# A change to a kernel

A Trainium2 kernel in raw Bass. Each change is traced through the code before it is run; then its result is given, and at the end why.

## The inputs

From the reference program:

~~~python
D_MODEL = 1024
BATCH = 1
SEQ = 256
DEPTH = 1
DEC_BATCH = 8
DEC_SEQ = 1
PAST_LEN = 1024
PAGE_SIZE = 128
HEAD_DIM = 64
A_HEADS = 8
A_WIDTH = A_HEADS * HEAD_DIM
A_DECAY_RANK = 64
A_ICLR_RANK = 64
A_GATE_RANK = 128
A_GN_EPS = 64e-5
B_HEADS = 8
B_KV_HEADS = 2
B_GROUP = B_HEADS // B_KV_HEADS
B_WIDTH = B_HEADS * HEAD_DIM
KV_WIDTH = B_KV_HEADS * HEAD_DIM
CMP_BLOCK = 32
CMP_HIDDEN = 128
SEL_BLOCK = 64
SEL_RATIO = SEL_BLOCK // CMP_BLOCK
TOP_N = 16
WINDOW = 512
Q_BLOCK = 128
FORCE_SCORE = 1e4
N_BUCKETS = 32
MAX_EXACT = N_BUCKETS // 2
MAX_DISTANCE = 1024
N_EXPERTS = 32
TOP_K = 4
D_FF = 1024
SWIGLU_ALPHA = 1.702
SWIGLU_LIMIT = 7.0
MOE_CHUNK = 128
NORM_EPS = 1e-6
NEG_INF = -1e30
A_COLS = (A_WIDTH, A_WIDTH, A_WIDTH, A_DECAY_RANK, A_ICLR_RANK, A_GATE_RANK)
A_PROJ = 3 * A_WIDTH + A_DECAY_RANK + A_ICLR_RANK + A_GATE_RANK
B_PROJ = B_WIDTH + 6 * KV_WIDTH + 3 * B_HEADS
GATE_PROJ = 2 * D_MODEL
MIX_COLS = (A_PROJ, B_PROJ, GATE_PROJ)
~~~

The reference program's inputs, by name, type and shape:

~~~text
x_prompt: float32 [1, 256, 1024]
x_sample: float32 [8, 1, 1024]
cache_cmp_kv: float32 [1, 80, 128, 2, 2, 64]
cache_sel_kv: float32 [1, 80, 128, 2, 2, 64]
state_win_kv: float32 [1, 8, 512, 2, 2, 64]
state_rwkv: float32 [1, 8, 8, 64, 64]
state_rwkv_shift: float32 [1, 8, 1792]
page_table: int32 [8, 8]
norm_attn: float32 [1, 1024]
w_in: float32 [1, 1024, 5144]
mu_shift: float32 [1, 1792]
w0: float32 [1, 512]
w_decay_up: float32 [1, 64, 512]
a0: float32 [1, 512]
w_iclr_up: float32 [1, 64, 512]
w_gate_up: float32 [1, 128, 512]
k_k: float32 [1, 512]
k_a: float32 [1, 512]
r_k: float32 [1, 8, 64]
ln_x_w: float32 [1, 512]
ln_x_b: float32 [1, 512]
pe_cmp_k: float32 [1, 32, 64]
pe_cmp_v: float32 [1, 32, 64]
w_cmp_k1: float32 [1, 2048, 128]
w_cmp_k2: float32 [1, 128, 64]
w_cmp_v1: float32 [1, 2048, 128]
w_cmp_v2: float32 [1, 128, 64]
rel_bias: float32 [32, 8]
w_br_a: float32 [1, 512, 1024]
w_br_b: float32 [1, 512, 1024]
w_out: float32 [1, 1024, 1024]
norm_ffn: float32 [1, 1024]
w_router: float32 [1, 1024, 32]
b_router: float32 [1, 32]
w_up: float32 [1, 32, 1024, 2048]
b_up: float32 [1, 32, 2048]
w_down: float32 [1, 32, 1024, 1024]
b_down: float32 [1, 32, 1024]
norm_final: float32 [1024]
~~~

## The kernel

This version passes the check below. Parts that the changes do not touch are left out, as marked.

~~~python
import math
from contextlib import ExitStack
import numpy as np
import concourse.bass as bass
from concourse import mybir
F32 = mybir.dt.float32
BF16 = mybir.dt.bfloat16
I32 = mybir.dt.int32
U32 = mybir.dt.uint32
ALU = mybir.AluOpType
ACT = mybir.ActivationFunctionType
AX = mybir.AxisListType.X
P = 128
D = 1024
KD = D // P
TP, TS = 256, 8
T = TP + TS
TILES = [(0, P), (P, P), (TP, TS)]
# ... lines 19 to 24 left out
NORM_EPS, GN_EPS = 1e-6, 64e-5
NPAGE, PAGE, NB = 8, 128, 8
PAST = NPAGE * PAGE
NEG = -1e30
SCALE = HD ** -0.5
NEXP, TOPK, FF = 32, 4, 1024
# ... lines 31 to 33 left out
SLOTS = 64
MORE = 16
# ... lines 36 to 42 left out
NPRM = _r
# ... lines 44 to 78 left out
def build(nc, a, o, scratch):
    ctx = ExitStack()
    with ctx:
        stage_sems = []
        def sem(name, lasting=False):
            s = nc.alloc_semaphore(name)
            if not lasting:
                stage_sems.append(s)
            return s
# ... lines 88 to 91 left out
        def sb(stack, name, shape, dt=F32, side=None):
            return stack.enter_context(nc.sbuf_tensor(name, shape, dt, side=side))
        def at(name, shape, place, dt=F32):
            return nc.alloc_sbuf_tensor_at(name, shape, dt, offset=place)
        class Signal:
            def __init__(self, name, lasting=False):
                self.sem, self.n = sem(name, lasting), 0
        def stepper(eng, chain):
            def step(ins, signal=None):
                s = signal or chain
                s.n += 1
                ins.then_inc(s.sem, 1)
                eng.wait_ge(s.sem, s.n)
            return step
        act_chain, dve_chain, pool_chain = (Signal(n + "_step", lasting=True) for n in ("act", "dve", "pool"))
        psum = ctx.enter_context(nc.psum_tensor("bank", [P, 8, 512], F32))
# ... lines 108 to 112 left out
        gain = sb(ctx, "ffn_gain", [P, D])
        R = {}
        after = P
# ... lines 116 to 140 left out
        def slot_of(k):
            return pairs[k // 2][:, k % 2, :]
# ... lines 143 to 176 left out
        def cmp_weights(sp, dst, late, done, paced=False):
# ... lines 178 to 218 left out
        def project(ps, ar, q, wc, av, br, vt, ktt, r, k, v):
            with nc.Block() as block, ExitStack() as st:
                hT = C["hT"]
                w = sb(st, "w_group", [P, 3, KD, 256])
                rows = sb(st, "prm_rows", [NPRM, P])
                ss = sb(st, "square_sums", [P, 3])
# ... lines 225 to 245 left out
                sq, ms, root, xn_ok = sem("squares"), sem("mean_squares"), sem("roots"), sem("xn_ready")
# ... lines 247 to 300 left out
                def _(act):
# ... lines 302 to 309 left out
                    def squares(i, t):
                        n = TILES[t][1]
                        sq_tmp = flat(br)[:, 0:D] if i % 2 == 0 else flat(br)[:, D:2 * D]
                        act.wait_ge(x_in[t], 16)
                        if i == 2:
                            act.wait_ge(sq, 1)
                        nc.scalar.activation(sq_tmp[0:n], x[0:n, t, :], ACT.Square, accum_out=ss[0:n, t:t + 1]).then_inc(sq, 1)
                    def rooted(i, t):
                        n = TILES[t][1]
                        act.wait_ge(ms, i + 1)
                        nc.scalar.activation(ss[0:n, t:t + 1], ss[0:n, t:t + 1], ACT.Sqrt).then_inc(root, 1)
# ... lines 321 to 376 left out
                def _(dve):
# ... lines 378 to 380 left out
                    def mean(i, t):
                        n = TILES[t][1]
                        dve.wait_ge(sq, i + 1)
                        ts_(ss[0:n, t:t + 1], ss[0:n, t:t + 1], 1.0 / D, NORM_EPS, ALU.mult, ALU.add).then_inc(ms, 1)
                    def scaled(i, t):
                        n = TILES[t][1]
                        dve.wait_ge(root, i + 1)
                        step(nc.vector.reciprocal(ss[0:n, t:t + 1], ss[0:n, t:t + 1]))
                        ts_(x[0:n, t, :], x[0:n, t, :], ss[0:n, t:t + 1], None, ALU.mult).then_inc(xn_ok, 1)
# ... lines 390 to 470 left out
                def _(pe):
# ... lines 472 to 533 left out
                    for i in range(6):
                        t0, n = TILES[i // 2]
# ... lines 536 to 566 left out
        def rwkv_chunks(ar, q, bk, wc, av, br, vt, ktt, r, v):
            with nc.Block() as block, ExitStack() as st:
                L, X, Y, AK, RK = (sb(st, "m_" + n, [P, 16, HD]) for n in ("L", "X", "Y", "AK", "RK"))
# ... lines 570 to 576 left out
                n, half = TS * 8, HD // 2
                sS, vec, val, s_in, wkv_out = (C[z] for z in ("sS", "vec", "val", "s_in", "wkv_out"))
                m_c, m_a, m_b = sem("at_bt_done"), sem("bt_rows_done"), sem("kt_rows_done")
                l_ok, y_ok, x_ok, rb_ok, ak_ok, rk_ok = (Signal("m_%s_ready" % z) for z in ("L", "Y", "X", "RB", "AK", "RK"))
# ... lines 581 to 584 left out
                nd, ne, sd, s_ok = sem("add_done"), sem("add_ready"), sem("step_done"), Signal("state_ready")
# ... lines 586 to 592 left out
                def _(sp):
                    heads = lambda t: t.rearrange("b (h d) -> (b h) d", h=8)
                    rows = lambda t, i: t.rearrange("b h i j -> (b h) (i j)")[:, half * HD * i:half * HD * (i + 1)]
# ... lines 596 to 646 left out
                def _(dve):
# ... lines 648 to 650 left out
                    pair = lambda b, j: psum[:, b:b + 2, :].rearrange("p a (m c f) -> p (a m) c f", m=4, c=2)[:, :, j, :]
# ... lines 652 to 706 left out
                def _(pe):
# ... lines 708 to 775 left out
                    def added(lo, lh, rh, start, ok):
# ... lines 777 to 801 left out
                    for c in range(1, 4):
# ... lines 803 to 807 left out
                        for m in range(4):
                            for gs in halves_of:
                                lo = HD * (4 * (c % 2) + m)
# ... lines 811 to 814 left out
                        for m in range(4):
                            for gs in halves_of:
                                lo = HD * (4 * (c % 2) + m)
# ... lines 818 to 829 left out
        def attend():
            with ExitStack() as st:
                sel = sb(st, "sel_rows", [P, NB, 2, 4, 256])
                rows = sb(st, "sel_row_ids", [P, 16], U32)
# ... lines 834 to 849 left out
        def compress(sel, rows, qg, yb, B0, B1, gtok, bin_):
            with nc.Block() as block, ExitStack() as st:
# ... lines 852 to 861 left out
                n_h, half = TS * 8, HD // 2
# ... lines 863 to 865 left out
                eps = sb(st, "gn_eps", [P, 1])
                sqr, aff, eps_ok = (sem("gn_" + z) for z in ("squares", "affine", "eps"))
# ... lines 868 to 896 left out
                    b = scratch["bias"].tensor
# ... lines 898 to 926 left out
                def _(act):
# ... lines 928 to 956 left out
                    for kv in range(2):
                        for g in range(2):
                            nc.scalar.activation(gl[:, kv, g, :], banks[4 + 2 * kv + g][:, 0:T], ACT.Gelu_apprx_tanh,
                                                 bias=peb[:, kv:kv + 1]).then_inc(gl_ok, 1)
# ... lines 961 to 1109 left out
        def attend_prompt(sel, rows, qg, yb, B0, B1, gtok, sc_, sel_in, bin_):
            with nc.Block() as block, ExitStack() as st:
# ... lines 1112 to 1130 left out
                def _(sp):
# ... lines 1132 to 1136 left out
                    sp.dma_start(sc_["bias"], bass.AP(scratch["bias"].tensor, ZERO, [[0, 16], [NX, 8], [1, PAST + 1]])).then_inc(sc_["in"], 16)
                    sp.wait_ge(cin, 16)
                @block.gpsimd
                def _(pool):
# ... lines 1141 to 1150 left out
                    for s in range(NB):
                        pool.wait_ge(mtd, s + 1)
                        for c in range(2):
                            pool.indirect_dma_start(sel[:, s, c].rearrange("p r n -> p (r n)"), None, src,
                                                    bass.IndirectOffsetOnAxis(ap=rows[:, 2 * s + c:2 * s + c + 1], axis=0)).then_inc(sel_in[s], 16)
                @block.scalar
                def _(act):
                    def gate(t):
                        act.wait_ge(mtd, t + 1)
                        nc.scalar.activation(gT[:, t, :], gate_bank(t)[:, 0:T], ACT.Tanh, scale=0.5).then_inc(mte, 1)
# ... lines 1161 to 1165 left out
                    for i, (h, tt) in enumerate(units):
                        nk = P * (tt + 1)
                        act.wait_ge(se_, i + 1)
                        for br in range(2):
                            ins = nc.scalar.activation(s_sb[:, i % 2, br, 0:nk], s_sb[:, i % 2, br, 0:nk], ACT.Exp,
                                                       bias=mx[:, i, br:br + 1], accum_out=den[:, i, br:br + 1])
# ... lines 1172 to 1177 left out
                        nc.scalar.activation(pTs[:, i % 2, 0:2 * nk], banks[2 + i % 2][:, 0:2 * nk], ACT.Copy).then_inc(te, 1)
                    gate(tile_beside[15])
                @block.vector
                def _(dve):
# ... lines 1182 to 1207 left out
                    def scores(i):
                        h, tt = units[i]
                        nk = P * (tt + 1)
                        bias = (B0, B1)[tt][:, h, ::-1][:, None, :].to_broadcast([P, 2, nk])
# ... lines 1212 to 1242 left out
                def _(pe):
# ... lines 1244 to 1314 left out
                    for i in range(16):
                        lo, n = (0, KD) if i < 8 else (KD // 2 * (i % 2), KD // 2)
# ... lines 1317 to 1323 left out
        def attend_samples(sel, qg, yb, B1, sc_, sel_in, br_in):
            with nc.Block() as block, ExitStack() as st:
                Q, bias, const, c_in = (sc_[z] for z in ("Q", "bias", "const", "in"))
# ... lines 1327 to 1336 left out
                ss, sw, PTc = b1[:, 0:PAST + 1], b1[:, PAST + 1:PAST + 514], b1[:, PAST + 514:PAST + 514 + P]
# ... lines 1338 to 1351 left out
                sexp, ptd, pte_a, pte_d, pv, y_ok, yt, ybt, ybe = (
                    sem("s_" + n) for n in ("exp", "p_turned", "pT_act", "pT_dve", "pv", "y_ready", "y_turned", "yb_turned", "yb_ready"))
# ... lines 1354 to 1372 left out
                def _(act):
# ... lines 1374 to 1377 left out
                    for u in by_act:
# ... lines 1379 to 1382 left out
                        if u == 5:
                            act.wait_ge(cx, 1)
                            nc.scalar.activation(sc[:], sc[:], ACT.Exp, bias=mx[:, 0:1], accum_out=den[:, 0:1]).then_inc(cexp, 1)
                    act.wait_ge(sx, 1)
                    nc.scalar.activation(ss, ss, ACT.Exp, bias=mx[:, 1:2], accum_out=den[:, 1:2]).then_inc(sexp, 1)
                    act.wait_ge(sx, 2)
                    nc.scalar.activation(sw, sw, ACT.Exp, bias=mx[:, 2:3], accum_out=den[:, 2:3]).then_inc(sexp, 1)
# ... lines 1390 to 1396 left out
                def _(dve):
# ... lines 1398 to 1466 left out
                    nc.vector.reduce_sum(y[:], parts.rearrange("p a d -> p d a"), axis=AX).then_inc(y_ok, 1)
                @block.tensor
                def _(pe):
# ... lines 1470 to 1473 left out
                    mmul(banks[0][:, 2 * P:2 * P + 24], one_b, sc_["gtok"][0:TS, 2, :], start=True, stop=True).then_inc(own_d, 1)
# ... lines 1475 to 1555 left out
                    pe.wait_ge(y_ok, 1)
# ... lines 1557 to 1559 left out
        def merge(sel, br_in):
            with nc.Block() as block, ExitStack() as st:
# ... lines 1562 to 1606 left out
                def _(act):
                    nc.scalar.activation(root_w[:], ident[:, 0:1], ACT.Sqrt)
                    for m in range(KD):
                        act.wait_ge(od, m + 1)
                        nc.scalar.activation(xT[:, m, :], banks[m % 2][:, 0:T], ACT.Copy, scale=0.5).then_inc(oe, 1)
                    act.wait_ge(partd, 1)
                    nc.scalar.activation(part[:, 0, :], banks[2][:, 0:T], ACT.Copy).then_inc(part_a, 1)
# ... lines 1614 to 1674 left out
        B, S = {}, {}
# ... lines 1676 to 1693 left out
        def route(st):
# ... lines 1695 to 1698 left out
            ss, top_d = sb(st, "ffn_ss", [P, 3]), sb(st, "top_below", [P, 3, TOPK])
# ... lines 1700 to 1720 left out
            ms, root, h_ok, td, te, lgd, rkd = (sem("rt_" + n) for n in (
                "ms", "root", "h_ready", "turned", "x_ready", "logits", "ranks"))
            more_ok, more_tab, more_rows = (sem("rt_more_" + n) for n in ("cells", "table", "rows"))
            own_ok, first_d, first_ok = (sem("rt_first_" + n) for n in ("pick", "summed", "rows"))
# ... lines 1725 to 1729 left out
            def act_routes(act):
                act.wait_ge(ms, 2)
                nc.scalar.activation(ss[:], ss[:], ACT.Sqrt).then_inc(root, 1)
                nc.scalar.activation(warm[:], ident[:, 0:1], ACT.Exp)
                def rows_out(i):
                    t, n, cols = i // 2, TILES[i // 2][1], slice(512 * (i % 2), 512 * (i % 2) + 512)
                    act.wait_ge(td, i + 1)
                    nc.scalar.activation(x[0:n, t, cols], row_banks[i][0:n, :], ACT.Copy).then_inc(te, 1)
                    if i == 0:
                        act.wait_ge(rst_ok, 1)
                    nc.scalar.activation(h[0:n, t, cols], row_banks[i][0:n, :], ACT.Copy, scale=ss[0:n, t:t + 1]).then_inc(h_ok, 1)
                    if i % 2:
                        t0 = TILES[t][0]
                        act.wait_ge(h_ok, i + 1)
                        act.dma_start(scratch["h"][t0:t0 + n, :], h[0:n, t, :]).then_inc(S["rows_stored"], 16)
# ... lines 1745 to 1751 left out
                nc.scalar.activation(B["x0"], banks[4], ACT.Copy).then_inc(first_ok, 1)
            def dve_routes(dve):
# ... lines 1754 to 1761 left out
                ts_(ss[:, 0:2], means(0, 2, P), NORM_EPS, None, ALU.add).then_inc(ms, 1)
                ts_(ss[0:TS, 2:3], means(2, 3, TS), NORM_EPS, None, ALU.add).then_inc(ms, 1)
                dve.wait_ge(root, 1)
                nc.vector.reciprocal(ss[:], ss[:]).then_inc(rst_ok, 1)
# ... lines 1766 to 1800 left out
                dve.wait_ge(S["x_turned"], 1)
# ... lines 1802 to 1856 left out
            def pool_routes_more(pool):
                pool.wait_ge(more_rows, 1)
            def pe_routes_more(pe):
# ... lines 1860 to 1866 left out
            def pe_routes(pe):
# ... lines 1868 to 1874 left out
                for i in range(6):
                    t0, n = TILES[i // 2]
# ... lines 1877 to 1907 left out
                mm.then_inc(S["x_turned"], 1)
# ... lines 1909 to 1917 left out
        def expert_tiles(B, S, st, sp_routes, pool_routes, act_routes, dve_routes, pe_routes, gains, dve_routes_more, pool_routes_more, pe_routes_more):
            early_banks = ((2, 7), (2, 4), (0, 2), (0, 3), (1, 5), (1, 6))
            late_banks = ((2, 4), (2, 2), (0, 3), (0, 5), (1, 0), (1, 1))
            LATE = 16
            linear_ok = sem("ex_linear_ready")
            root_in = sb(st, "root_table", [P, 1])
            names = ("w", "x_in", "x_turned", "xT", "up", "g", "lin", "sig", "l", "h", "h_turned", "hT", "down", "y_ready", "comb", "idx", "pick", "tw", "back", "added")
            w_in, x_in, x_turned, xT_ready, up_done, g_ready, lin_ready, sig_ready, l_ok, h_ready, h_turned, hT_ready, \
# ... lines 1926 to 1944 stand in the diff
                    sp_routes(sp)
                    def up(e, wait, parts=range(4), first_free=False):
                        for q in parts:
                            if first_free and q == 0:
                                sp.wait_ge(S["up_used"], 1)
                            elif wait and q < 3:
                                sp.wait_ge(S["up_used"], 3 * (e - 1) + q + 1)
                            elif wait:
                                sp.wait_ge(S["up_done"], e)
                            sp.dma_start(pairs[q][:],
                                         a["w_up"][0][bass.ds(e, 1), 256 * q:256 * q + 256, :].rearrange("e (p c) n -> (e p) c n", c=2)
                                         ).then_inc(ring_in[2 * q], 16)
                    def down(e, half, wait):
                        for j in range(2):
                            slot = 8 + 4 * half + 2 * j
                            if wait and j < 1:
                                sp.wait_ge(S["down_used"], 1 * (e - 2) + j + 1)
                            elif wait:
                                sp.wait_ge(S["down_done"], e - 1)
                            sp.dma_start(pairs[slot // 2][:],
                                         a["w_down"][0][bass.ds(e, 1), 512 * j:512 * j + 512, :].rearrange("e (p b c) n -> (e p) b (c n)", b=2, c=2)
                                         ).then_inc(ring_in[slot], 16)
                    up(1, True, (1, 2, 3))
                    up(2, True, first_free=True)
# ... lines 1969 to 1978 stand in the diff
                        for k in range(8):
# ... lines 1980 to 1989 stand in the diff
                    sp.wait_ge(win_copied, 16)
                    sp.wait_ge(outs.sem, outs.n)
                @block.gpsimd
                def _(pool):
                    step = stepper(pool, pool_chain)
                    last_row = pool.to_reg(2 * T - 1)
                    def gather(e, n, wait):
                        if wait:
                            pool.wait_ge(S["x_in"], 16 * (e - 1))
                        nc.gpsimd.tensor_copy(B["si"][:], src_row[:, bass.ds(e, 1)]).then_inc(S["idx"], 1)
                        pool.wait_ge(S["idx"], n)
                        if wait:
                            pool.wait_ge(S["x_turned"], e)
                        pool.nop(nofuse=True)
                        pool.indirect_dma_start(B["xg"][:], None, halves(scratch["h"]), bass.IndirectOffsetOnAxis(ap=B["si"][:, 0:1], axis=0),
                                                bounds_check=last_row, oob_is_err=False).then_inc(S["x_in"], 16)
                    pool_routes(pool)
# ... lines 2007 to 2013 stand in the diff
                        pool.wait_ge(idx, c + 1)
                        if not first:
                            pool.wait_ge(x_turned, c)
                        pool.nop(nofuse=True)
# ... lines 2018 to 2025 stand in the diff
                    def turned_h(e):
                        act.wait_ge(S["h_turned"], e + 1)
                        nc.scalar.activation(B["hT"][:].rearrange("p a b -> p (a b)"), banks[7][:], ACT.Copy).then_inc(S["hT_ready"], 1)
                    def sigmoid(e):
                        act.wait_ge(S["g_ready"], e + 1)
                        nc.scalar.activation(B["sig"][:], B["g"][:], ACT.Sigmoid, scale=1.702).then_inc(S["sig_ready"], 1)
                    def rows(e, wait):
                        act.wait_ge(S["down_done"], e + 1)
                        if wait:
                            act.wait_ge(S["comb"], 3 * e)
                        nc.scalar.activation(B["y"][:], banks[4][:], ACT.Copy).then_inc(S["y_ready"], 1)
                    sigmoid(0)
                    turned_h(0)
                    sigmoid(1)
                    rows(0, False)
                    with act.Fori(2, LATE) as e:
                        turned_h(e - 1)
                        sigmoid(e)
# ... lines 2044 to 2056 stand in the diff
                        nc.scalar.activation(B["sig"][:], B["g"][:], ACT.Sigmoid, scale=1.702).then_inc(sig_ready, 1)
                        act.wait_ge(h_turned, c + 1)
                        copy(B["hT"][:].rearrange("p a b -> p (a b)"), banks[7]).then_inc(hT_ready, 1)
# ... lines 2060 to 2079 stand in the diff
                    dve_routes(dve)
                    def gained_x(e):
                        dve.wait_ge(S["x_turned"], e + 1)
                        gains(banks[6])
                    def back(e):
                        nc.vector.tensor_copy(B["tw"][:], slot_tw[:, bass.ds(e, 1), :].rearrange("p c j -> p (c j)")).then_inc(S["tw_read"], 1)
                        dve.wait_ge(S["tw_read"], e + 1)
                        nc.vector.tensor_scalar(B["back"][:], B["iota"][:], B["tw"][:, 0:1], B["tw"][:, 1:2], ALU.is_equal, ALU.mult).then_inc(S["back_ready"], 1)
                    def adds(e, wait, to):
                        if wait:
                            dve.wait_ge(S["added"], 6 * e)
                        for i, (t, bank) in enumerate(to):
                            n = TILES[t][1]
                            dve.wait_ge(S["comb"], 3 * e + i // 2 + 1)
                            dst = x[0:n, t, 512 * (i % 2):512 * (i % 2) + 512]
                            nc.vector.tensor_tensor(dst, banks[bank][0:n, :], dst, ALU.add).then_inc(S["added"], 1)
                    def pick_upper(e):
                        nc.vector.tensor_copy(B["pick_up"][:], B["pick"][:, bass.ds(e, 1)].to_broadcast([2 * NEXP, SLOTS])).then_inc(S["pick_up"], 1)
# ... lines 2098 to 2104 stand in the diff
                        dve.wait_ge(S["g_ready"], e + 1)
                        dve.wait_ge(S["u_read"], e + 1)
                        nc.vector.scalar_tensor_tensor(lin[:], lin[:], 1.0, g[:], ALU.add, ALU.mult).then_inc(linear_ok, 1)
# ... lines 2108 to 2114 stand in the diff
                    gained_x(1)
                    tile(1)
                    gained_x(2)
                    pick_lower(1)
                    adds(0, False, early_banks)
                    back(1)
# ... lines 2121 to 2147 stand in the diff
                        nc.vector.tensor_copy(B["pick_up"][:], B["pick"][:, bass.ds(e, 1)].to_broadcast([2 * NEXP, SLOTS])).then_inc(pick_ok, 1)
                        dve.wait_ge(x_turned, c + 1)
                        for k in range(2):
# ... lines 2151 to 2165 left out
                        nc.vector.tensor_scalar(B["back"][:], B["iota"][:], B["tw"][:, 0:1], B["tw"][:, 1:2], ALU.is_equal, ALU.mult).then_inc(back_ok, 1)
                        dve.wait_ge(comb_ok, c + 1)
                        for i, (t, bank) in enumerate(sums):
                            n = TILES[t][1]
                            dst = x[0:n, t, 512 * (i % 2):512 * (i % 2) + 512]
# ... lines 2171 to 2197 stand in the diff
                    def turn_x(e, back=False):
                        pe.wait_ge(S["x_in"], 16 * e)
                        if back:
                            pe.wait_ge(S["added"], 6 * (e - 2))
                        for k in range(4):
                            mm = nc.tensor.transpose(banks[6][:, P * k:P * k + P], B["xg"][:, 256 * (k // 2):256 * (k // 2) + 256].rearrange("s (p c) -> s c p", c=2)[:, k % 2, :], ident)
                        mm.then_inc(S["x_turned"], 1)
                    def turn_h(e):
                        pe.wait_ge(S["h_ready"], e + 1)
                        for k in range(4):
                            mm = nc.tensor.transpose(banks[7][:, P * k:P * k + P], B["h"][:].rearrange("s (p c) -> s c p", c=4)[:, k, :], ident)
                        mm.then_inc(S["h_turned"], 1)
                    def comb(e, wait, to, read=None):
                        pe.wait_ge(S["y_ready"], e + 1)
                        pe.wait_ge(S["back_ready"], e + 1)
                        if wait:
                            pe.wait_ge(S["added"], 6 * e)
                        for i, (t, bank) in enumerate(to):
                            if bank == 0:
                                pe.wait_ge(S["u_read"], read)
                            hs = slice(SLOTS * (i % 2), SLOTS * (i % 2) + SLOTS)
                            mm = mmul(banks[bank], B["back"][hs, P * t:P * t + P], B["y"][hs, :], start=True, stop=True)
                            if i % 2:
                                mm.then_inc(S["comb"], 1)
                    def up(e, wait, back, late=False, first_pair=None, e_ninth=False):
                        if late:
                            pe.wait_ge(S["added"], 6 * (e - 1))
# ... lines 2225 to 2227 left out
                        for n in (0, 2, 1, 3):
                            lo, es = SLOTS * (n % 2), slice(NEXP * (n // 2), NEXP * (n // 2) + NEXP)
                            mmul(banks[n // 2][lo:lo + SLOTS, :], B["pick_up"][es, :], B["bias"][es, 512 * n:512 * n + 512], start=True, stop=False)
                        pe.wait_ge(S["xT_ready"], e + 1)
                        for k in range(KD):
                            if back and k == 2:
                                comb(e - 2, back > 1, early_banks)
                            if back and k == 4:
                                pe.wait_ge(S["added"], 6 * (e - 2) + 1)
                            if wait and not late and k == 4:
                                turn_h(e - 1)
                            if first_pair is not None and k == 0:
# ... lines 2240 to 2244 left out
                            for n in range(4):
                                lo = SLOTS * (n % 2)
                                mm = mmul(banks[n // 2][lo:lo + SLOTS, :], B["xT"][:, k % 4, SLOTS * (k // 4):SLOTS * (k // 4) + SLOTS],
                                          (ninth[:, k, :] if e_ninth and k < 2 else slot_of(k))[:, 512 * n:512 * n + 512], start=False, stop=(k == KD - 1))
                            if k % 2 and k < KD - 1:
# ... lines 2250 to 2256 stand in the diff
                            pe.wait_ge(S["added"], 6 * (e - 1) + 1)
                        pe.wait_ge(S["pick_down"], e + 1)
# ... lines 2259 to 2264 stand in the diff
                                k = 4 * j + c
                                for n in range(2):
                                    mm = mmul(banks[4][SLOTS * n:SLOTS * n + SLOTS, :], B["hT"][:, k % 4, SLOTS * (k // 4):SLOTS * (k // 4) + SLOTS],
                                              slot_of(8 + 4 * half + 2 * j + c // 2)[:, D * (c % 2) + 512 * n:D * (c % 2) + 512 * n + 512], start=False, stop=(k == KD - 1))
                            if j < 1:
                                mm.then_inc(S["down_used"], 1)
                        mm.then_inc(S["down_done"], 1)
                    pe_routes(pe)
                    up(0, False, 0, False, ring_in[0])
                    turn_x(1)
                    up(1, True, 0, False, S["ninth_in"], True)
                    turn_x(2)
                    down(0, 0, 0, False)
                    up(2, True, 1)
                    turn_x(3, True)
                    down(1, 0, 1, True)
# ... lines 2281 to 2309 stand in the diff
                        pe.wait_ge(x_in, 16 * (c + 1))
                        for k in range(4):
                            mm = nc.tensor.transpose(banks[6][:, P * k:P * k + P], B["xg"][:, P * k:P * k + P], ident)
                        mm.then_inc(x_turned, 1)
# ... lines 2314 to 2316 left out
                        for n in range(4):
                            lo = SLOTS * (n % 2)
                            for k in range(KD):
                                mmul(banks[n // 2][lo:lo + SLOTS, :], B["xT"][:, k % 4, SLOTS * (k // 4):SLOTS * (k // 4) + SLOTS],
                                     slot_of(k)[:, 512 * n:512 * n + 512], start=(k == 0), stop=False)
                            mm = mmul(banks[n // 2][lo:lo + SLOTS, :], B["pick_up"][0:NEXP, :], B["bias"][0:NEXP, 512 * n:512 * n + 512], start=False, stop=True)
# ... lines 2323 to 2327 left out
                        pe.wait_ge(hT_ready, c + 1)
                        for n in range(2):
                            lo = SLOTS * n
                            for k in range(KD):
                                mmul(banks[4][lo:lo + SLOTS, :], B["hT"][:, k % 4, SLOTS * (k // 4):SLOTS * (k // 4) + SLOTS],
                                     slot_of(8 + k // 2)[:, D * (k % 2) + 512 * n:D * (k % 2) + 512 * n + 512], start=(k == 0), stop=False)
                            mm = mmul(banks[4][lo:lo + SLOTS, :], B["pick_up"][0:NEXP, :], B["bias"][0:NEXP, 2 * FF + 512 * n:2 * FF + 512 * n + 512], start=False, stop=True)
                        mm.then_inc(down_done, 1)
                        pe.wait_ge(y_ready, c + 1)
                        pe.wait_ge(back_ok, c + 1)
                        for i, (t, bank) in enumerate(sums):
# ... lines 2339 to 2346 stand in the diff
        clear_semaphores()
        expert_buffers()
        experts()
        bridge.close()
CONST_NAMES = ("c_masks", "c_carry", "c_hot", "c_cmp_seen", "c_cols", "c_samples", "c_numbers", "c_rank", "c_dest", "c_pick")
SCRATCH = [("rwkv_in", (6, TS, 512), F32), ("rwkv_out", (TS, 512), F32),
           ("bias", (8, NX), F32), ("h", (T, D), F32)]
# ... lines 2354 to 2357 left out
OUTS = [('y_p', (1, TP, D)), ('y_s', (TS, 1, D)), ('cmp_p', (1, 1, TP, 2, 2, HD)), ('sel_p', (1, 1, TP, 2, 2, HD)),
        ('win_p', (1, 1, TP, 2, 2, HD)), ('wkv_p', (1, 1, 8, HD, HD)), ('shift_p', (1, 1, AP_COLS)),
        ('cmp_s', (1, TS, 1, 2, 2, HD)), ('sel_s', (1, TS, 1, 2, 2, HD)), ('win_s', (1, TS, 512, 2, 2, HD)),
# ... lines 2361 to 2377 left out
~~~

## The check

Each version is built for the chip and then run in the instruction-level simulator with its race detector on. The run must end, and the outputs must be finite and agree with the reference within bounds. A version can fail by a data race, a semaphore race, a deadlock, NaN or inf, wrong values, a read of memory that it has not written, or a refusal by the build. The simulator fills memory that was never written with NaN and refuses most reads of bytes that still belong to an earlier tile.

## Change 1, to the kernel above

~~~diff
--- before.py
+++ after.py
@@ -1926,19 +1926,21 @@
                 down_done, y_ready, comb_ok, idx, pick_ok, tw_read, back_ok, added = (sem("more_" + n) for n in names)
             y = B["y"]
             sums = ((0, 2), (0, 3), (1, 5), (1, 6), (2, 7), (2, 0))
-            sq_out, z = ([slot_of(3 * i + t)[:, 0:D] for t in range(3)] for i in range(2))
-            ss = sb(st, "final_ss", [P, 3])
-            sq, ms, root, y_ok = (sem("fin_" + n) for n in ("squares", "ms", "root", "y_ready"))
-            x_ok = Signal("fin_x_ready")
+            sq_out, z = [slot_of(t)[:, 0:D] for t in range(3)], slot_of(3)[0:TS, 0:D]
+            ss, eps = sb(st, "final_ss", [P, 3]), sb(st, "final_eps", [P, 1])
+            sq, root, z_ok, s_ok, eps_ok = (sem("fin_" + n) for n in ("squares", "roots", "sample_gained", "sample_scale", "eps"))
+            y_ok = [sem(f"fin_y_ready{t}") for t in range(3)]
             def more_of(eng):
                 return eng.value_load(over[0:1, 0:1], min_val=0, max_val=MORE)
-            def each(eng, tile, count=None, routes_more=None):
+            def each(eng, tile, count=None, routes_more=None, done=None):
                 with eng.If((more_of(eng) if count is None else count) > 0):
                     if routes_more is not None:
                         routes_more(eng)
                     tile(0, eng.value_load(over[0:1, MORE:MORE + 1], min_val=0, max_val=NEXP - 1), True)
                     with eng.Fori(1, MORE) as c:
                         tile(c, eng.value_load(over[0:1, bass.ds(c + MORE, 1)], min_val=0, max_val=NEXP - 1), False)
+                    if done is not None:
+                        done(eng)
             with nc.Block() as block:
                 @block.sync
                 def _(sp):
@@ -1969,10 +1971,11 @@
                     down(2, 0, True)
                     up(3, True)
                     down(3, 1, True)
-                    with sp.Fori(2, NEXP // 2) as pair:
-                        for half in range(2):
-                            up(2 * pair + half, True)
-                            down(2 * pair + half, half, True)
+                    def pairs_of_experts(lo, hi):
+                        with sp.Fori(lo, hi) as pair:
+                            for half in range(2):
+                                up(2 * pair + half, True)
+                                down(2 * pair + half, half, True)
                     def further(c, e, first):
                         if not first:
                             sp.wait_ge(down_done, c)
@@ -1980,10 +1983,16 @@
                             sp.dma_start(slot_of(k), a["w_up"][0][bass.ds(e, 1), P * k:P * k + P, :].rearrange("e p n -> (e p) n")).then_inc(w_in, 16)
                             sp.dma_start(slot_of(8 + k // 2)[:, D * (k % 2):D * (k % 2) + D],
                                          a["w_down"][0][bass.ds(e, 1), P * k:P * k + P, :].rearrange("e p n -> (e p) n")).then_inc(w_in, 16)
-                    sp.wait_ge(S["down_done"], NEXP)
-                    each(sp, further)
-                    for t, (t0, n) in enumerate(TILES):
-                        sp.wait_ge(y_ok, t + 1)
+                    def ring_empty(sp):
+                        sp.wait_ge(S["down_done"], LATE)
+                    def ring_empty_again(sp):
+                        sp.wait_ge(down_done, MORE)
+                    pairs_of_experts(2, LATE // 2)
+                    each(sp, further, None, ring_empty, ring_empty_again)
+                    pairs_of_experts(LATE // 2, NEXP // 2)
+                    for t in (0, 2, 1):
+                        t0, n = TILES[t]
+                        sp.wait_ge(y_ok[t], 1)
                         dst = o["y_p"][0, t0:t0 + n, :] if t < 2 else o["y_s"][:, 0, :]
                         sp.dma_start(dst, x[0:n, t, :]).then_inc(outs.sem, 16)
                         outs.n += 16
@@ -2007,7 +2016,7 @@
                     step(nc.gpsimd.memset(B["xg"][:], 0.0))
                     pool.wait_ge(S["table_read"], 1)
                     gather(1, 1, False)
-                    with pool.Fori(1, NEXP - 1) as e:
+                    with pool.Fori(1, LATE - 1) as e:
                         gather(e + 1, e + 1, True)
                     def further(c, e, first):
                         nc.gpsimd.tensor_copy(B["si"][:], src_row[:, bass.ds(c + NEXP, 1)]).then_inc(idx, 1)
@@ -2018,8 +2027,15 @@
                         pool.indirect_dma_start(B["xg"][:], None, halves(scratch["h"]), bass.IndirectOffsetOnAxis(ap=B["si"][:, 0:1], axis=0),
                                                 bounds_check=last_row, oob_is_err=False).then_inc(x_in, 16)
                         pool.wait_ge(x_in, 16 * (c + 1))
-                    pool.wait_ge(S["x_turned"], NEXP)
-                    each(pool, further, None, pool_routes_more)
+                    def rows_taken(pool):
+                        pool.wait_ge(x_turned, MORE)
+                    pool.wait_ge(S["x_turned"], LATE)
+                    each(pool, further, None, pool_routes_more, rows_taken)
+                    with pool.Fori(LATE - 1, NEXP - 1) as e:
+                        gather(e + 1, e + 1, True)
+                    (_, n2) = TILES[2]
+                    pool.wait_ge(S["added"], 6 * (NEXP - 1) + 2)
+                    nc.gpsimd.tensor_tensor(z, x[0:n2, 2, :], gain[0:n2, :], ALU.mult).then_inc(z_ok, 1)
                 @block.scalar
                 def _(act):
                     act_routes(act)
@@ -2044,13 +2060,6 @@
                         rows(e - 1, True)
                     turned_h(LATE - 1)
                     rows(LATE - 1, True)
-                    with act.Fori(LATE, NEXP - 1) as e:
-                        sigmoid(e)
-                        turned_h(e)
-                        rows(e, True)
-                    sigmoid(NEXP - 1)
-                    turned_h(NEXP - 1)
-                    rows(NEXP - 1, True)
                     copy = lambda dst, bank: nc.scalar.activation(dst, bank[:], ACT.Copy)
                     def further(c, e, first):
                         act.wait_ge(g_ready, c + 1)
@@ -2060,20 +2069,24 @@
                         act.wait_ge(down_done, c + 1)
                         copy(y[:], banks[4]).then_inc(y_ready, 1)
                     each(act, further)
+                    with act.Fori(LATE, NEXP - 1) as e:
+                        sigmoid(e)
+                        turned_h(e)
+                        rows(e, True)
+                    sigmoid(NEXP - 1)
+                    turned_h(NEXP - 1)
                     nc.scalar.activation(root_in[:], ident[:, 0:1], ACT.Sqrt)
-                    act.wait_ge(x_ok.sem, 1)
-                    def squares(t, n):
+                    rows(NEXP - 1, True)
+                    act.wait_ge(eps_ok, 2)
+                    for i, t in enumerate((2, 0, 1)):
+                        n = TILES[t][1]
+                        act.wait_ge(S["added"], 6 * (NEXP - 1) + 2 * i + 2)
                         nc.scalar.activation(sq_out[t][0:n], x[0:n, t, :], ACT.Square, accum_out=ss[0:n, t:t + 1]).then_inc(sq, 1)
-                    def rooted(t, n):
-                        act.wait_ge(ms, t + 1)
-                        nc.scalar.activation(ss[0:n, t:t + 1], ss[0:n, t:t + 1], ACT.Sqrt).then_inc(root, 1)
-                    (_, n0), (_, n1), (_, n2) = TILES
-                    squares(0, n0)
-                    squares(1, n1)
-                    rooted(0, n0)
-                    squares(2, n2)
-                    rooted(1, n1)
-                    rooted(2, n2)
+                        act.wait_ge(sq, i + 1)
+                        nc.scalar.activation(ss[0:n, t:t + 1], ss[0:n, t:t + 1], ACT.Sqrt, bias=eps[0:n, 0:1], scale=1.0 / D).then_inc(root, 1)
+                    act.wait_ge(z_ok, 1)
+                    act.wait_ge(s_ok, 1)
+                    nc.scalar.activation(x[0:TS, 2, :], z, ACT.Copy, scale=ss[0:TS, 2:3]).then_inc(y_ok[2], 1)
                 @block.vector
                 def _(dve):
                     g, lin, h = B["g"], B["lin"], B["h"]
@@ -2098,7 +2111,7 @@
                     def pick_lower(e):
                         dve.wait_ge(S["down_done"], e)
                         nc.vector.tensor_copy(B["pick_down"][:], B["pick"][:, bass.ds(e, 1)].to_broadcast([2 * NEXP, SLOTS])).then_inc(S["pick_down"], 1)
-                    def tile(e):
+                    def tile(e, picked=True):
                         dve.wait_ge(S["up_done"], e + 1)
                         nc.vector.tensor_scalar(g[:], banks[0][:], 7.0, None, ALU.min).then_inc(S["g_ready"], 1)
                         nc.vector.tensor_scalar(lin[:], banks[1][:], 7.0, -7.0, ALU.min, ALU.max).then_inc(S["u_read"], 1)
@@ -2108,7 +2121,8 @@
                         dve.wait_ge(linear_ok, e + 1)
                         dve.wait_ge(S["sig_ready"], e + 1)
                         nc.vector.tensor_tensor(h[:], lin[:], B["sig"][:], ALU.mult).then_inc(S["h_ready"], 1)
-                        pick_upper(e + 1)
+                        if picked:
+                            pick_upper(e + 1)
                     back(0)
                     dve.wait_ge(S["rows_stored"], 48)
                     tile(0)
@@ -2121,27 +2135,21 @@
                     tile(2)
                     gained_x(3)
                     pick_lower(2)
-                    with dve.Fori(3, LATE) as e:
+                    with dve.Fori(3, LATE - 1) as e:
                         adds(e - 2, True, early_banks)
                         back(e - 1)
                         tile(e)
                         gained_x(e + 1)
                         pick_lower(e)
+                    adds(LATE - 3, True, early_banks)
+                    back(LATE - 2)
+                    tile(LATE - 1, False)
+                    pick_lower(LATE - 1)
                     adds(LATE - 2, True, late_banks)
                     back(LATE - 1)
-                    with dve.Fori(LATE, NEXP - 1) as e:
-                        pick_lower(e)
-                        tile(e)
-                        gained_x(e + 1)
-                        adds(e - 1, True, late_banks)
-                        back(e)
-                    pick_lower(NEXP - 1)
-                    tile(NEXP - 1)
-                    adds(NEXP - 2, True, late_banks)
-                    back(NEXP - 1)
                     more_tiles = more_of(dve)
-                    adds(NEXP - 1, True, late_banks)
-                    dve.wait_ge(S["added"], 6 * NEXP)
+                    adds(LATE - 1, True, late_banks)
+                    dve.wait_ge(S["added"], 6 * LATE)
                     def further(c, e, first):
                         if not first:
                             dve.wait_ge(down_done, c)
@@ -2171,27 +2179,35 @@
                             nc.vector.tensor_tensor(dst, banks[bank][0:n, :], dst, ALU.add).then_inc(added, 1)
                         dve.wait_ge(added, 6 * (c + 1))
                     each(dve, further, more_tiles, dve_routes_more)
+                    pick_upper(LATE)
+                    gained_x(LATE)
+                    pick_lower(LATE)
+                    tile(LATE)
+                    gained_x(LATE + 1)
+                    back(LATE)
+                    with dve.Fori(LATE + 1, NEXP - 1) as e:
+                        pick_lower(e)
+                        tile(e)
+                        gained_x(e + 1)
+                        adds(e - 1, True, late_banks)
+                        back(e)
+                    nc.vector.memset(ss[:], 0.0).then_inc(eps_ok, 1)
+                    nc.vector.memset(eps[:], NORM_EPS).then_inc(eps_ok, 1)
+                    pick_lower(NEXP - 1)
+                    tile(NEXP - 1, False)
+                    adds(NEXP - 2, True, late_banks)
+                    back(NEXP - 1)
+                    adds(NEXP - 1, True, late_banks)
                     step = stepper(dve, dve_chain)
-                    step(nc.vector.memset(ss[:], 0.0), x_ok)
-                    def gained(t, n):
-                        step(nc.vector.tensor_tensor(z[t][0:n], x[0:n, t, :], gain[0:n, :], ALU.mult))
-                    def mean(t, n):
-                        dve.wait_ge(sq, t + 1)
-                        nc.vector.tensor_scalar(ss[0:n, t:t + 1], ss[0:n, t:t + 1], 1.0 / D, NORM_EPS, ALU.mult, ALU.add).then_inc(ms, 1)
-                    def scaled(t, n):
-                        dve.wait_ge(root, t + 1)
-                        step(nc.vector.reciprocal(ss[0:n, t:t + 1], ss[0:n, t:t + 1]))
-                        nc.vector.tensor_scalar(x[0:n, t, :], z[t][0:n], ss[0:n, t:t + 1], None, ALU.mult).then_inc(y_ok, 1)
-                    (_, n0), (_, n1), (_, n2) = TILES
-                    gained(0, n0)
-                    mean(0, n0)
-                    gained(1, n1)
-                    mean(1, n1)
-                    scaled(0, n0)
-                    gained(2, n2)
-                    mean(2, n2)
-                    scaled(1, n1)
-                    scaled(2, n2)
+                    for i, t in enumerate((2, 0, 1)):
+                        n = TILES[t][1]
+                        dve.wait_ge(root, i + 1)
+                        if t == 2:
+                            nc.vector.reciprocal(ss[0:n, t:t + 1], ss[0:n, t:t + 1]).then_inc(s_ok, 1)
+                        else:
+                            step(nc.vector.reciprocal(ss[0:n, t:t + 1], ss[0:n, t:t + 1]))
+                            dve.wait_ge(S["added"], 6 * NEXP)
+                            nc.vector.scalar_tensor_tensor(x[0:n, t, :], x[0:n, t, :], ss[0:n, t:t + 1], gain[0:n, :], ALU.mult, ALU.mult).then_inc(y_ok[t], 1)
                 @block.tensor
                 def _(pe):
                     mmul = nc.tensor.matmul
@@ -2250,7 +2266,6 @@
                                 mm.then_inc(S["up_used"], 1)
                         mm.then_inc(S["up_done"], 1)
                     def down(e, pair, half, wait, late=False):
-                        pe.wait_ge(S["hT_ready"], e + 1)
                         if wait:
                             pe.wait_ge(S["y_ready"], e)
                         if late:
@@ -2259,6 +2274,7 @@
                         for n in range(2):
                             mmul(banks[4][SLOTS * n:SLOTS * n + SLOTS, :], B["pick_down"][0:NEXP, :], B["bias"][0:NEXP, 2 * FF + 512 * n:2 * FF + 512 * n + 512],
                                  start=True, stop=False)
+                        pe.wait_ge(S["hT_ready"], e + 1)
                         for j in range(2):
                             pe.wait_ge(ring_in[8 + 4 * half + 2 * j], 16 * (pair + 1))
                             for c in range(4):
@@ -2281,29 +2297,23 @@
                     up(3, True, 2)
                     turn_x(4, True)
                     down(2, 1, 0, True)
-                    with pe.Fori(2, LATE // 2) as pair:
+                    with pe.Fori(2, LATE // 2 - 1) as pair:
                         up(2 * pair, True, 2)
                         turn_x(2 * pair + 1, True)
                         down(2 * pair - 1, pair - 1, 1, True)
                         up(2 * pair + 1, True, 2)
                         turn_x(2 * pair + 2, True)
                         down(2 * pair, pair, 0, True)
+                    up(LATE - 2, True, 2)
+                    turn_x(LATE - 1, True)
+                    down(LATE - 3, LATE // 2 - 2, 1, True)
+                    up(LATE - 1, True, 2)
+                    pe.wait_ge(S["added"], 6 * (LATE - 2))
+                    down(LATE - 2, LATE // 2 - 1, 0, True)
                     comb(LATE - 2, True, late_banks, LATE)
                     turn_h(LATE - 1)
                     down(LATE - 1, LATE // 2 - 1, 1, True, True)
-                    def expert(e, pair, half, more):
-                        up(e, True, 0, True)
-                        comb(e - 1, True, late_banks, e + 1)
-                        if more:
-                            turn_x(e + 1)
-                        turn_h(e)
-                        down(e, pair, half, True, True)
-                    with pe.Fori(LATE // 2, NEXP // 2 - 1) as pair:
-                        for half in range(2):
-                            expert(2 * pair + half, pair, half, True)
-                    expert(NEXP - 2, NEXP // 2 - 1, 0, True)
-                    expert(NEXP - 1, NEXP // 2 - 1, 1, False)
-                    comb(NEXP - 1, True, late_banks, NEXP)
+                    comb(LATE - 1, True, late_banks, LATE)
                     def further(c, e, first):
                         if not first:
                             pe.wait_ge(added, 6 * c)
@@ -2339,8 +2349,27 @@
                             hs = slice(SLOTS * (i % 2), SLOTS * (i % 2) + SLOTS)
                             mm = mmul(banks[bank], B["back"][hs, P * t:P * t + P], y[hs, :], start=True, stop=True)
                         mm.then_inc(comb_ok, 1)
-                    pe.wait_ge(S["added"], 6 * NEXP)
-                    each(pe, further, None, pe_routes_more)
+                    def sums_taken(pe):
+                        pe.wait_ge(added, 6 * MORE)
+                    pe.wait_ge(S["added"], 6 * LATE)
+                    each(pe, further, None, pe_routes_more, sums_taken)
+                    def expert(e, pair, half, more, behind=True):
+                        up(e, True, 0, True)
+                        if behind:
+                            comb(e - 1, True, late_banks, e + 1)
+                        if more:
+                            turn_x(e + 1)
+                        turn_h(e)
+                        down(e, pair, half, True, True)
+                    turn_x(LATE)
+                    expert(LATE, LATE // 2, 0, True, False)
+                    expert(LATE + 1, LATE // 2, 1, True)
+                    with pe.Fori(LATE // 2 + 1, NEXP // 2 - 1) as pair:
+                        for half in range(2):
+                            expert(2 * pair + half, pair, half, True)
+                    expert(NEXP - 2, NEXP // 2 - 1, 0, True)
+                    expert(NEXP - 1, NEXP // 2 - 1, 1, False)
+                    comb(NEXP - 1, True, late_banks, NEXP)
         rwkv()
         clear_semaphores()
         attend()
~~~

### Trace

1. Hunks in order.
 - Setup: `sq_out` becomes slots 0..2, `z` becomes `slot_of(3)[0:TS, 0:D]`. New `eps`. New semaphores `z_ok`, `s_ok`, `eps_ok` and three `y_ok`; `ms` and `x_ok` go. `each` gains `done`.
 - sync: the expert loop is split at LATE=16 with the overflow tiles between; the output order is 0, 2, 1.
 - gpsimd: gathers are split at 16; a final `tensor_tensor` writes `z`.
 - scalar: experts 16..31 move after `each`; the final norm is rewritten.
 - vector: `tile(e, picked)`; experts 16..31 move after `each`; the norm uses `scalar_tensor_tensor`.
 - tensor: `down` waits `hT_ready` after the bias matmuls; experts 16..31 move after `each`.

2. Gathers. The first loop e=1..14 makes gathers 2..15. `pool.wait_ge(S["x_turned"], LATE)`: does the count reach 16 without gather 16? `gained_x(e)` waits e+1, so one increment comes from routing and `turn_x(1)`..`turn_x(15)` add 15. PE issues 1..4, the loop pairs 2..6 issue 5..14, then `turn_x(LATE - 1)`. The count is 16. Then gather(16) waits `x_in` 16*15=240 (15 gathers), `idx` 16 and `x_turned` 16, all met. The last loop trip e=30 makes gather 31.

3. If the overflow branch is taken, does its gather collide in `xg` or `si`? Entry follows turn 15, which waited `x_in` 240, so `si` and `xg` are both consumed. On exit `x_turned` >= MORE and `further` itself waits `x_in` 16*(c+1). The tile count is always MORE: c=0 plus 1..15. Ordered.

4. Weight ring. `pairs_of_experts(2, 8)` loads 4..15. In the branch `ring_empty` waits `down_done` 16 before slots are overwritten, and `ring_empty_again` waits 16 more downs before expert 16 loads. Where the branch is not taken, up(16) waits `up_used` 3*15+q+1 or `up_done` 16, and down(16) waits `down_used` 15 or `down_done` 15: the ordinary ring. `ring_in` counts are untouched, since `further` uses `w_in`.

5. `sp` now loads `over` after loading expert 15, without the old wait on `down_done` 32. Is it written? down(15) waited `S["down_done"]` 14, which needs DVE's post-routing work. The writer of `over` is in left-out routing lines; DVE also branches on it before `dve_routes_more`, so it precedes that function. No fault is visible.

6. PE up to the split. Pair 6 ends with up(13), turn_x(14), down(12). Then up(14), which combines 12 and turns h 13; turn_x(15); down(13); up(15), which combines 13 and turns h 14; `pe.wait_ge(S["added"], 6 * (LATE - 2))` = 84; down(14). Did dropping `turn_x(16, True)` lose bank 4's protection? Its wait was 6*14=84 and the new line states it. DVE reaches 84 through `adds(LATE - 3)` before `tile(15)`: no cycle.

7. comb(14) waits y_ready 15, back_ready 15, added 84 and u_read 16 from `tile(15, False)`. turn_h(15), then down(15): y_ready 15, added 85, pick_down 16. DVE runs `pick_lower(15)` (down_done 15, from down(14)) before adds(14), so no circular wait. comb(15): y_ready 16, back_ready 16, added 90. ACT's rows(15) waits comb 45 = 15*3. DVE adds(15) reaches 96, and PE waits 96.

8. After the split, DVE: `pick_upper(16)` replaces the one skipped in tile(15), and it also rewrites what `further` left in `pick_up`. It follows up_done 16. `gained_x(16)` waits x_turned 17 from `turn_x(LATE)`. PE does turn_x(16), then up(16): banks 0 and 1 were used by comb(15), whose six adds are covered by 96. turn_x(17) overwrites bank 6 after xT_ready 17. down(16) needs pick_down 17; DVE's `pick_lower(16)` needs only down_done 16 and precedes tile(16).

9. Second trip: up(17) needs pick_up from tile(16) and xT_ready 18 from `gained_x(17)`, whose x_turned 18 came in expert(16). comb(16) needs back_ready 17, which `back(LATE)` gives, and u_read 18, from tile(17) at DVE loop e=17. That loop's `pick_lower(17)` waits down_done 17, already issued. gained_x(18) then waits turn_x(18), after comb(16). rows(16) waits comb 48, met by 16 combs. No cycle.

10. Middle and end: DVE e=17..30, PE pairs 9..14 (18..29), then 30 with turn_x(31), then 31. DVE: pick_lower(31), tile(31), adds(30), back(31), adds(31). comb(31) waits added 186. Reaches 192.

11. Moved `hT_ready` wait. The bias matmul now starts bank 4 earlier. For wait=True, y_ready e says ACT has copied bank 4. Earlier combs into it are covered by added 6(e-1)+1 when late, because (2,4) is first, and by turn_x's 6(e-1) or the new 84 when early. For down(0) no y_ready guards it: could ACT still read bank 4 into `B["x0"]`? That copy signals `first_ok`. Its consumer is left out; the rows are expert 0's input, which PE turns before up(0) can use xT. Bank 7's ACT copy is a different bank. No visible conflict.

12. `hT` itself: the wait still precedes its first read. turned_h(e) follows turn_h(e), which PE issues after down(e-1), and the Trainium skill's tensor-engine page says matmuls complete in program order. Closed.

13. Final norm on ACT. Late sums order t=2,2,0,0,1,1, so the waits 188, 190, 192 match tiles 2, 0, 1. `sq_out` slots 0..2 are dead: comb(31) follows up(31). `eps_ok` 2 covers both memsets. Square, then wait sq i+1, then `Sqrt` with scale 1/D and bias eps: the same value as before. Three separate waits order the in-place `ss` uses.

14. Sample tile. Pool multiplies x[2] by `gain` into slot 3 after 188: both inputs and the output are SBUF, legal for GpSimd. DVE takes the reciprocal of ss column 2 after root 1. ACT waits `z_ok` and `s_ok`, then copies with a per-partition scale, a form `rows_out` already uses, into x[2]. Its own Square read was awaited by sq 1. No DVE access of x[2] remains. The load of `gain` is in left-out lines; before, DVE read it with no local wait, and Pool follows DVE's adds through `added`.

15. Prompt tiles: root 2 and 3 imply Square finished on that tile. `step` awaits the reciprocal, `added` 192 awaits the sums, then x*(1/rms)*gain in place. Three distinct `y_ok` semaphores keep the two producers from meeting one wait. sp stores tiles 0, 2, 1 by those.

16. Shared buffers across the branch: pick_up, pick_down, back, xT, hT, y, g, lin, sig are all rewritten per expert after it. `sums_taken` (96) and DVE's own `added` wait drain them. The more_ semaphores are separate. What `dve_routes_more` writes is left out; whether it disturbs `pick`, `src_row` or `slot_tw` columns 16..31 cannot be shown. Three more semaphores and one [P,1] tile are small growth.

17. Weighing: every count across the split closes and no certain fault appears. The remaining risk is in the unseen overflow routing and down(0)'s bank 4. The riskiest new access is the early bias start in bank 4; it is closed by `pe.wait_ge(S["y_ready"], e)` together with the `added` waits. The forecast is a pass.

Verdict before the run: it passes the check (chance of passing: 80 in 100).

### Result

The version passed the check. It also gave the right result on a Trainium2 chip.

## Why change 1 passed

A near version failed with a data race:

~~~text
PsumBankConflict: PSUM bank conflict (core 0): PE WRITE(bank) and the earlier DVE READ(bank) both use PSUM bank 4, partitions 0-31, and nothing orders them: the earlier instruction is DVE instruction #756 and engine PE is only synchronized with DVE instructions through #755.
Prior Instruction I-5911 : DVE TensorTensor wait:S[ex_comb]>=40 out=[dt.float32@x_set+2560:[[3072, 8], [1, 512]]] in=[dt.float32@bank_set+2048:[[4096, 8], [1, 512]], dt.float32@x_set+2560:[[3072, 8], [1, 512]]] op=AluOpType.add  update:S[ex_added]++1
[cut]
~~~

From that version to this one:

~~~diff
--- before.py
+++ after.py
@@ -2309,4 +2309,5 @@
                     down(LATE - 3, LATE // 2 - 2, 1, True)
                     up(LATE - 1, True, 2)
+                    pe.wait_ge(S["added"], 6 * (LATE - 2))
                     down(LATE - 2, LATE // 2 - 1, 0, True)
                     comb(LATE - 2, True, late_banks, LATE)
~~~

The change drops `turn_x(16, True)` from the last early pair. Besides turning rows, that call carried `pe.wait_ge(S["added"], 6 * (e - 2))`, which is 84 and protected bank 4 in the passing kernel. The new line `pe.wait_ge(S["added"], 6 * (LATE - 2))` restores 84 before down(14) writes `banks[4]`.

The near version differs only by that line. Its message names a DVE add waiting `ex_comb` >= 40 that reads bank 4 into x tile 2. With `3 * e + i // 2 + 1` and `early_banks`, this is the second add of adds(13), which brings `added` to 80. up(15) waits only `6 * (e - 2) + 1`, or 79. That is the first add, from bank 7, and likely #755; #756 is left unordered. The other waits in down(14) do not cover it: `y_ready` is ACT's, and `pick_down` 15 and `hT_ready` 15 rest on DVE work that precedes adds(13). The PE write is not named; it is likely the bias matmul of down(14).

The rule comes from the message and from the Trainium skill's PSUM page: two engines must not touch one bank and quadrant at once. adds(13) stands before `tile(LATE - 1, False)` and needs only comb(13), already issued, so the wait makes no cycle.

The trace in hindsight. The forecast was right. Step 6 decided it: it named the lost 84 and the line that restores it, the very wait whose absence failed the near version.

Step 11 is false in "by turn_x's 6(e-1)": for an early down(e), turn_x(e+2) waits 6e, as down(3) after turn_x(5) waits 18. For down(14), 6(e-1) is 78, short of the 80 needed.

Steps 5, 11, 14 and 16 rested partly on left-out lines: the writer of `over`, the consumer of `first_ok`, the load of `gain` and the body of `dve_routes_more`. The pass settles these doubts for the simulator's run; the chip run shows only a right result.

To carry over. When a loop's last trip is peeled and a call is dropped, list the waits inside that call and check which later PSUM write relied on them. Recount whether the nearest remaining wait covers every read of that bank, since here 79 covered bank 7 but not bank 4.
